# A change to a kernel

A Trainium2 kernel in raw Bass. Each change is traced through the code before it is run; then its result is given, and at the end why.

## The inputs

From the reference program:

~~~python
D_MODEL = 2048
BATCH = 1
SEQ = 512
DEPTH = 2
GRID_W = 64
CTX_LEN = 256
HEAD_DIM = 128
HALF_DIM = HEAD_DIM // 2
AXIS_FREQS = HEAD_DIM // 4
ROPE_THETA = 10000.0
N_HEADS_A = 8
N_KV_A = 2
N_HEADS_B = 8
N_KV_B = 2
G_A = N_HEADS_A // N_KV_A
G_B = N_HEADS_B // N_KV_B
Q_BLOCK = 128
WINDOW = 128
BAND = Q_BLOCK + 2 * WINDOW
ATTN_SCALE = HEAD_DIM ** -0.5
NEG_INF = -1e30
Q_W = (N_HEADS_A + N_HEADS_B) * HEAD_DIM
KV_A_W = N_KV_A * HEAD_DIM
KV_B_W = N_KV_B * HEAD_DIM
KV_W = 2 * KV_A_W + 2 * KV_B_W
ATTN_WIDTH = Q_W
EVEN_IN = Q_W + KV_W + ATTN_WIDTH
POOL_WIDTH = D_MODEL
POOL_SIZES = (2, 4, 8, 16)
N_POOL_GROUPS = len(POOL_SIZES)
POOL_GROUP = POOL_WIDTH // N_POOL_GROUPS
ODD_IN = 2 * POOL_WIDTH
EPS = 1e-6
N_EVEN = (DEPTH + 1) // 2
N_ODD = DEPTH // 2
DEPTH_2 = 1
SB_HEADS = D_MODEL // (2 * HEAD_DIM)
RET_HEADS = D_MODEL // (2 * HEAD_DIM)
SB_WIDTH = SB_HEADS * HEAD_DIM
RET_WIDTH = RET_HEADS * HEAD_DIM
MIX_WIDTH = SB_WIDTH + RET_WIDTH
RET_CHUNK = 128
def setup_inputs(seed=0):
    out = dict(first_inputs(seed))
    for name, value in second_inputs(seed + 1).items():
        if name != "x":
            out[name + "_2"] = value
    return out
def setup_inputs(seed=0):
    import zlib
    import numpy as np
    out = dict(_drawn_inputs(seed))
    spreads = {}
    factors = {'ev_pre_g': 2.772,
     'ev_post_g': 3.002,
     'ev_q_norm': 8.0,
     'ev_k_norm': 8.0,
     'ev_sink': 8.0,
     'od_post_g': 3.659,
     'norm_gain_2': 4.48,
     'sb_q_gain_2': 8.0,
     'sb_k_gain_2': 8.0,
     'ret_norm_gain_2': 8.0}
    for name, (base, spread) in spreads.items():
        noise = np.random.default_rng([zlib.crc32(name.encode()), seed]).standard_normal(out[name].shape)
        drawn = base * np.exp(spread * noise) if base else spread * noise
        out[name] = __import__('jax').numpy.asarray(drawn.astype(out[name].dtype))
    for name, factor in factors.items():
        out[name] = (out[name] * factor).astype(out[name].dtype)
    return out
~~~

## The kernel

This version passes the check below. Parts that the changes do not touch are left out, as marked.

~~~python
from contextlib import ExitStack
import concourse.bass as bass
from concourse import mybir
F32 = mybir.dt.float32
F32R = mybir.dt.float32r
ALU = mybir.AluOpType
ACT = mybir.ActivationFunctionType
AX_X = mybir.AxisListType.X
P = 128
D = 2048
KT = 16
SEQ = 512
CTX = 256
EPS = 1e-6
SCALE = 128.0 ** -0.5
NAT_LOG_EXP = 6
INPUTS = [
    "x", "c", "ctx", "c_ctx", "ev_mod_w", "ev_mod_b", "ev_pre_g", "ev_post_g", "ev_w_in", "ev_q_norm",
    "ev_k_norm", "ev_sink", "ev_w_out", "od_mod_w", "od_mod_b", "od_pre_g", "od_post_g", "od_w_in",
    "od_pool_w", "od_pool_scale", "od_w_out", "c_2", "w_ada_2", "b_ada_2", "norm_gain_2", "w_in_2",
    "sb_q_gain_2", "sb_k_gain_2", "ret_norm_gain_2", "w_out_2",
]
TABLES = ["t_sq", "t_mask", "t_sb", "t_r4", "t_rope_a", "t_rope_b", "t_rcnt", "t_decay"]
class Line:
    def __init__(self, sem):
        self.sem, self.n, self.ops = sem, 0, []
    def do(self, fn, after=(), sig=True):
        if sig:
            self.n += 1
        self.ops.append((fn, [m for m in after if m is not None], self.sem if sig else None, 1))
        return (self.sem, self.n) if sig else None
    def dma(self, out, in_, slot, after=()):
        slot.n += 16
        self.ops.append((lambda e: e.dma_start(out, in_), [m for m in after if m is not None], slot.sem, 16))
        return (slot.sem, slot.n)
    def emit(self, eng):
        seen = {}
        for fn, after, sem, by in self.ops:
            for s, v in after:
                if seen.get(s.name, 0) < v:
                    eng.wait_ge(s, v)
                    seen[s.name] = v
            ins = fn(eng)
            if sem is not None:
                ins.then_inc(sem, by)
class Slot:
    def __init__(self, sem):
        self.sem, self.n = sem, 0
def program(nc, T, out):
    with ExitStack() as ctx:
        build(nc, ctx, T, out)
def build(nc, ctx, T, out):
    base = nc.sbuf_base
    end = nc.sbuf_usable_end
    arena = ctx.enter_context(nc.sbuf_tensor("arena", [P, (end - base) // 4 - 64], F32))
    del arena
    top = [(base + 63) // 64 * 64]
    def place(name, shape, dt, at=None):
        size = 4
        for s in shape[1:]:
            size *= s
        if at is None:
            at = top[0]
            top[0] += (size + 31) // 32 * 32
            assert top[0] <= end - 32, (name, top[0], end)
        return nc.alloc_sbuf_tensor_at(name, list(shape), dt, offset=at), at
    def sem(name):
        return ctx.enter_context(nc.semaphore(name))
    def slot(name):
        return Slot(sem(name))
    HHI, _ = place("HHI", [P, KT, SEQ], F32R)
    HLO, _ = place("HLO", [P, KT, SEQ], F32R)
    Y, y0 = place("Y", [P, KT, SEQ], F32)
    CLO, _ = place("CLO", [P, KT, CTX], F32R, y0)
    NR, NS = 3, 3
    RAW = [place(f"RAW{i}", [P, 4, 256], F32)[0] for i in range(NR)]
    WHI = [place(f"WHI{i}", [P, 4, 256], F32R)[0] for i in range(NS)]
    WLO = [place(f"WLO{i}", [P, 4, 256], F32R)[0] for i in range(NS)]
    MRAW = [place(f"MRAW{i}", [P, 4, 256], F32)[0] for i in range(2)]
    MACC = [place(f"MACC{i}", [P, 256], F32)[0] for i in range(2)]
    SQ2 = [place(f"SQ{i}", [P, SEQ], F32)[0] for i in range(2)]
    TM, _ = place("TM", [P, SEQ], F32)
    TY, _ = place("TY", [P, SEQ], F32)
    TT_, _ = place("TT", [P, SEQ], F32)
    IDN, _ = place("IDN", [P, P], F32)
    ONE, _ = place("ONE", [P, P], F32)
    CS, _ = place("CS", [P, SEQ], F32)
    SN, _ = place("SN", [P, SEQ], F32)
    MK, _ = place("MK", [P, 3, P], F32)
    COL, _ = place("COL", [P, 304], F32)
    MOD, _ = place("MOD", [P, 3, 48], F32)
    MODX, _ = place("MODX", [P, 32], F32)
    SC, _ = place("SC", [P, 48], F32)
    SM, _ = place("SM", [P, 64], F32)
    s0 = top[0]
    room = end - 32 - s0
    def scratch(name, shape, dt, off):
        size = 4
        for s in shape[1:]:
            size *= s
        assert off + size <= room, (name, off, size, room)
        return place(name, shape, dt, s0 + off)[0]
    K1 = 1024
    PR = [scratch(f"PR{i}", [P, P], F32, 46 * K1 - 1536 + i * 512) for i in range(3)]
    XN = [scratch(f"XN{i}", [P, D], F32, 16 * K1 + i * 8 * K1) for i in range(3)]
    CT = scratch("CT", [P, KT, CTX], F32, 0)
    KTA = scratch("KTA", [P, 4, 768], F32, 0)
    VV = scratch("VV", [P, 6, 512], F32, 12 * K1)
    PB = [scratch(f"PB{i}", [P, 768], F32, 24 * K1 + i * 3 * K1) for i in range(2)]
    PT = scratch("PT", [P, 6, SEQ], F32, 30 * K1)
    CHI = scratch("CHI", [P, KT, CTX], F32R, 24 * K1)
    ROW = [scratch(f"ROW{i}", [4, 256], F32, 40 * K1 + i * K1) for i in range(2)]
    SCR = scratch("SCR", [P, KT, 4], F32R, 42 * K1)
    SC4 = scratch("SC4", [P, KT, 4], F32, 42 * K1 + 256)
    SACC = scratch("SACC", [P, SEQ], F32, 44 * K1)
    XR = scratch("XR", [P, KT, SEQ], F32, 0)
    UP = [scratch(f"UP{i}", [P, 4, 544], F32, i * 8704) for i in range(3)]
    PHI = scratch("PHI", [P, 4, SEQ], F32R, 26112)
    PLO = scratch("PLO", [P, 4, SEQ], F32R, 26112 + 8192)
    RC = scratch("RC", [P, SEQ], F32, 26112 + 16384)
# ... lines 121 to 123 left out
    SPH = scratch("SPH", [P, 1280], F32R, 24 * K1)
    SPL = scratch("SPL", [P, 1280], F32R, 29 * K1)
    DK = scratch("DK", [P, SEQ], F32, 24 * K1)
    LS = scratch("LS", [P, SEQ], F32, 34 * K1)
    LSB = scratch("LSB", [P, SEQ], F32, 36 * K1)
    WB = [scratch(f"WB{i}", [P, SEQ], F32, 38 * K1 + i * 2 * K1) for i in range(2)]
    TA = [scratch(f"TA{i}", [P, SEQ], F32, 42 * K1 + i * 2 * K1) for i in range(2)]
    TRIR = scratch("TRIR", [P, P], F32R, 46 * K1)
    ONER = scratch("ONER", [P, P], F32R, 46 * K1 + 512)
    def bank(name, n=512):
        return ctx.enter_context(nc.psum_tensor(name, [P, n], F32))
    G = [[bank("G0"), bank("G1")], [bank("G2"), bank("G3")]]
    S = bank("S", 1024)
    TB = bank("TB")
    OB = bank("OB")
    pe, act, dve, pool, sp = (Line(sem(n)) for n in ("s_pe", "s_act", "s_dve", "s_pool", "s_sp"))
# ... lines 140 to 151 left out
    XS = nc.dram_tensor("x_spill", [P, KT, SEQ], F32)
    XO = [scratch(f"XO{i}", [P, SEQ], F32, 32 * K1 + i * 2 * K1) for i in range(4)]
    ofree = [None] * 4
    def write_out(q, x_free):
        cnt = 0
        for i in range(4):
            bank_, key = ((TB, "tb"), (OB, "ob"))[i % 2]
            for j in range(4):
                k = 4 * q + j
                m = tr(bank_[:, j * P:(j + 1) * P], Y[:, k, i * P:(i + 1) * P], [y_marks[k], tmp[key]], sig=j == 3)
            tmp[key] = (vcopy if i % 2 else acopy)(XO[i][:, :], bank_[:, :], [m, ofree[i]] + x_free)
            ofree[i] = pool.dma(out[0, i * P:(i + 1) * P, 512 * q:512 * q + 512], XO[i][:, :], s_out[i],
                                [tmp[key]])
            yield
    def emit_all():
        with nc.Block() as block:
            @block.sync
            def _(eng):
                sp.emit(eng)
            @block.gpsimd
            def _(eng):
                pool.emit(eng)
                for s in s_out + s_raw + s_mraw:
                    eng.wait_ge(s.sem, s.n)
                eng.wait_ge(s_spill.sem, s_spill.n)
            @block.scalar
            def _(eng):
                act.emit(eng)
            @block.vector
            def _(eng):
                dve.emit(eng)
            @block.tensor
            def _(eng):
                pe.emit(eng)
    def mm(o, l, r, start, stop, after=(), sig=False):
        return pe.do(lambda e: e.matmul(o, l, r, start=start, stop=stop, skip_group_check=True), after, sig)
    def tr(o, i, after=(), sig=False):
        return pe.do(lambda e: e.transpose(o, i, IDN[:, :]), after, sig)
    def af(o, i, f, after=(), bias=0.0, scale=1.0, acc=None):
        if acc is None:
            return act.do(lambda e: e.activation(o, i, f, bias=bias, scale=scale), after)
        return act.do(lambda e: e.activation(o, i, f, bias=bias, scale=scale, accum_out=acc), after)
    def acopy(o, i, after=(), scale=1.0):
        return act.do(lambda e: e.activation(o, i, ACT.Copy, scale=scale), after)
    def tt(o, a, b, op, after=()):
        return dve.do(lambda e: e.tensor_tensor(o, a, b, op), after)
    def ts(o, a, s1, s2, op0, op1, after=()):
        if op1 is None:
            return dve.do(lambda e: e.tensor_scalar(o, a, s1, None, op0), after)
        return dve.do(lambda e: e.tensor_scalar(o, a, s1, s2, op0, op1), after)
    def stt(o, a, s, b, op0, op1, after=()):
        return dve.do(lambda e: e.scalar_tensor_tensor(out=o, in0=a, scalar=s, in1=b, op0=op0, op1=op1), after)
    def vcopy(o, i, after=()):
        return dve.do(lambda e: e.tensor_copy(o, i), after)
    def vset(o, v, after=()):
        return dve.do(lambda e: e.memset(o, v), after)
    def f(t):
        return t.bitcast(F32)
    MUL, ADD, SUB, MAX, MIN = ALU.mult, ALU.add, ALU.subtract, ALU.max, ALU.min
    def weight(w, n0, nk=KT, k0=0):
        return [w[(k0 + c) * P:(k0 + c + 4) * P, n0:n0 + 256].rearrange("(t p) n -> p t n", p=P)
                for c in range(0, nk, 4)]
    def out_units(w):
        a, b = weight(w, 0), weight(w, 256)
        return [a[:3] + b[:3] + a[3:] + b[3:]] + [weight(w, 256 * i) for i in range(2, 8)]
# ... lines 217 to 240 left out
    def load_next():
        i = at["load"]
        if i < len(chunks):
            loaded[i] = sp.dma(RAW[i % NR][:, :, :], chunks[i], s_raw[i % NR], [raw_free[i % NR]])
            at["load"] += 1
    def split_next():
        i = at["split"]
        if i < len(chunks):
            r, s = i % NR, i % NS
            a = acopy(WHI[s][:, :, :], RAW[r][:, :, :], [loaded[i], split_free[s]])
            b = tt(WLO[s][:, :, :], RAW[r][:, :, :], f(WHI[s][:, :, :]), SUB, [a])
            raw_free[r] = b
            split[i] = (a, b)
            at["split"] += 1
            load_next()
    background = []
    def step(gens):
        for g in list(gens):
            try:
                next(g)
            except StopIteration:
                if g in background:
                    background.remove(g)
    def finish(g):
        if g in background:
            for _ in g:
                pass
            background.remove(g)
    bank_free = [[None, None], [None, None]]
    gates = [[], []]
    def gated(pair):
        while gates[pair]:
            finish(gates[pair].pop())
    def unit(work):
        u = at["unit"]
        at["unit"] += 1
        nch = len(units[u])
        at["pair"] += nch // 8 + 1
        done = None
        for c in range(nch):
            i = at["use"]
            at["use"] += 1
            while at["split"] < min(i + NS, len(chunks)) and at["split"] <= i:
                split_next()
            s = i % NS
            after = list(split[i])
            done = work(4 * c, WHI[s], WLO[s], c == 0, c == nch - 1, after)
            split_free[s] = done
            while at["split"] < min(i + NS, len(chunks)):
                split_next()
            step([mods])
        return done
    def gemm(hi, lo, ready, extra=None):
        pair = at["pair"] % 2
        gated(pair)
        banks, free = G[pair], bank_free[pair]
        def work(k0, wh, wl, first, last, after):
            done = None
            for nt in range(2):
                cols = slice(nt * P, nt * P + P)
                for j in range(4):
# ... lines 302 to 310 left out
                    mm(o, a, lo[:, k, :], False, False)
                    done = mm(o, b, hi[:, k, :], False, end, sig=(fin or end) and extra is None)
                    if extra is not None:
                        eo, ehi, elo, eready, efree = extra
                        w = [m for m in eready[k]]
                        if first and j == 0 and nt == 0:
# ... lines 317 to 345 left out
                    if k == 0:
                        w = w + [bank_free[pair][nt]]
                    o = G[pair][nt][:, :]
                    end = k == 15
                    mm(o, wh[:, j, cols], hi[:, k, :], k == 0, False, w)
                    mm(o, wh[:, j, cols], lo[:, k, :], False, False)
                    done = mm(o, wl[:, j, cols], hi[:, k, :], False, end, sig=end or (nt == 1 and j == 3))
                    if end:
                        ends[u].append(done)
                    if j % 2:
                        step(background)
            return done
        unit(work)
        return [((first_pair + u) % 2, G[(first_pair + u) % 2], ends[u]) for u in range(2)]
    def gemm_tok(tiles, outs, frees):
        def work(k0, wh, wl, first, last, after):
            done = None
            for i, (hi, lo, ready) in enumerate(tiles):
                for j in range(4):
                    k = k0 + j
                    w = after + [m for m in ready[k]]
                    begin = first and j == 0 and i % 2 == 0
                    if begin:
                        w = w + [frees[i // 2]]
                    mm(outs(i), hi(k), wh[:, j, :], begin, False, w)
                    mm(outs(i), lo(k), wh[:, j, :], False, False)
                    done = mm(outs(i), hi(k), wl[:, j, :], False, last and j == 3,
                              sig=i == len(tiles) - 1 and j == 3)
                step(background)
            return done
        return unit(work)
    sp.dma(IDN[:, :], T["t_sq"][0], s_cst)
    m_cst = sp.dma(ONE[:, :], T["t_sq"][1], s_cst)
    z0 = vset(PR[1][:, :], 0.0)
    z1 = vset(PR[2][:, :], 0.0)
    def params(pr, r, src, n, after=()):
        return (sp if pr else act).dma(PR[pr][r:r + n, :], src.rearrange("(t p) -> t p", p=P), s_par, after)
    params(0, 0, T["c"][0], 16)
    params(0, 16, T["c_ctx"], 16)
    params(0, 32, T["c_2"][0], 16)
    params(0, 48, T["ev_pre_g"][0], 16)
    params(0, 64, T["ev_post_g"][0], 16)
    params(0, 80, T["od_pre_g"][0], 16)
    params(0, 96, T["od_post_g"][0], 16)
    params(0, 112, T["norm_gain_2"][0], 16)
    params(1, 0, T["od_pool_scale"][0], 16, [z0, z1])
    params(1, 16, T["ret_norm_gain_2"][0], 8)
    params(1, 24, T["ev_q_norm"][0], 1)
    params(1, 25, T["ev_k_norm"][0], 1)
    params(1, 26, T["sb_q_gain_2"][0], 1)
    params(1, 27, T["sb_k_gain_2"][0], 1)
    params(1, 32, T["ev_mod_b"][0], 48)
    params(1, 80, T["od_mod_b"][0], 48)
    params(2, 0, T["b_ada_2"][0], 48)
    sp.dma(SM[0:4, 40:42], T["t_r4"], s_par)
    m_par = act.dma(SM[0:1, 0:8], T["ev_sink"], s_par)
    m_xn = [pool.dma(XN[i][:, :], T["ctx"][0, i * P:(i + 1) * P, :], s_xn[i]) for i in range(2)]
    m_xn.append(pool.dma(XN[2][:, :], T["x"][0, 0:P, :], s_xn[2]))
    m_rope = pool.dma(CS[:, :], T["t_rope_a"][0], s_rope)
    m_rope = pool.dma(SN[:, :], T["t_rope_a"][1], s_rope)
    m_mk = pool.dma(MK[:, 0:2, :], T["t_mask"].rearrange("a p n -> p a n"), s_tri)
    act.do(lambda e: e.add_instruction(mybir.InstLoadActFuncSet(
        act_func_set_id=NAT_LOG_EXP, name=nc.get_next_instruction_name(),
        engine=mybir.EngineType.Activation, ins=[], outs=[])), (), False)
    tr(TB[:, 0:P], PR[0][:, :], [m_cst, m_par])
    tr(TB[:, P:2 * P], PR[1][:, :])
    tr(TB[:, 2 * P:3 * P], PR[2][:, :])
    m_t = mm(TB[:, 384:392], ONE[0:1, :], SM[0:1, 0:8], True, True, sig=True)
    m_col = vcopy(COL[:, :], TB[:, 0:304], [m_t])
    m_snk = ts(SM[:, 8:16], TB[:, 384:392], -1.0, None, MUL, None, [m_t])
    m_snk = ts(SM[:, 16:24], TB[:, 384:392], 1.0, None, MUL, None, [m_snk])
    a1 = af(SC[:, :], COL[:, 0:48], ACT.Abs, [m_col])
    a1 = af(SC[:, :], SC[:, :], ACT.Exp, [a1], scale=-1.0)
    a1 = af(SC[:, :], SC[:, :], ACT.Ln, [a1], bias=1.0)
    d1 = stt(SC[:, :], COL[:, 0:48], 0.0, SC[:, :], MIN, SUB, [a1])
    a1 = af(SC[:, :], SC[:, :], ACT.Exp, [d1])
    m_sc = tt(SC[:, :], COL[:, 0:48], SC[:, :], MUL, [a1])
    scv = SC[:, :].rearrange("p (v k) -> p k v", k=KT)[:, :, 0:2]
    z2 = vset(SC4[:, :, :], 0.0, [m_col])
    z2 = vcopy(SC4[:, :, 0:2], scv, [z2, m_sc])
    a1 = acopy(SCR[:, :, 0:2], scv, [m_sc])
    m_scr4 = tt(SCR[:, :, 2:4], scv, f(SCR[:, :, 0:2]), SUB, [a1, z2])
    tmp = {"sq": [None, None], "chain": None, "tb": m_snk, "ob": None}
    def rstd(n, bank_ap, m_stat, count, extra=()):
        m = ts(TM[:, 0:n], bank_ap, 1.0 / count, EPS, MUL, ADD, [m_stat, tmp["chain"]] + list(extra))
        a = af(TY[:, 0:n], TM[:, 0:n], ACT.Ln, [m])
        a = af(TY[:, 0:n], TY[:, 0:n], ACT.Exp, [a], scale=-0.5)
        b = tt(TT_[:, 0:n], TY[:, 0:n], TY[:, 0:n], MUL, [a])
        b = stt(TT_[:, 0:n], TT_[:, 0:n], -0.5, TM[:, 0:n], MUL, MUL, [b])
        b = stt(TY[:, 0:n], TT_[:, 0:n], 1.5, TY[:, 0:n], ADD, MUL, [b])
        return m, b
    nat = [("c", 0), ("c", 1)] + [("x", i) for i in range(4)]
    xs = {}
    def x_prep():
        ring = [None] * 3
        bank2, key = [TB, OB], ["tb", "ob"]
        cnt = 0
        for n, (what, i) in enumerate(nat):
            r = n % 3
            if n >= 3:
                m_xn.append(pool.dma(XN[r][:, :], T["x"][0, i * P:(i + 1) * P, :], s_xn[r], [ring[r]]))
            for q in range(4):
                b = cnt % 2
                for j in range(4):
                    k = 4 * q + j
                    m = tr(bank2[b][:, j * P:(j + 1) * P], XN[r][:, k * P:(k + 1) * P],
                           [m_xn[n], tmp[key[b]], m_cst], sig=j == 3)
                dst = (CT if what == "c" else Y)[:, 4 * q:4 * q + 4, i * P:(i + 1) * P]
                src = bank2[b][:, :].rearrange("p (j n) -> p j n", j=4)
                if b:
                    tmp["ob"] = vcopy(dst, src, [m])
                else:
                    tmp["tb"] = acopy(dst, src, [m])
                cnt += 1
                if q % 2:
                    yield
            ring[r] = m
        both = [tmp["tb"], tmp["ob"]]
        xs["in"] = [m]
        xs["spill"] = pool.dma(XS.ap(), Y[:, :, :], s_spill, both)
        for name, tiles, n, bank_, key_ in (("x", Y, SEQ, TB, "tb"), ("c", CT, CTX, OB, "ob")):
            m = None
            for k in range(KT):
                m = stat_tile(tiles, n, k, both, bank_, tmp[key_])
                if k % 2:
                    yield
            tmp[key_], y_ = rstd(n, bank_[:, 0:n], m, D)
            yield
            for k in range(KT):
                if name == "x":
                    d = tt(Y[:, k, :], Y[:, k, :], TY[:, 0:n], MUL, [y_, xs["spill"]])
                else:
                    d = tt(CT[:, k, :], CT[:, k, :], TY[:, 0:n], MUL, [y_])
                if k % 2:
                    yield
            tmp["chain"] = d
            xs[name] = d
        yield
    def stat_tile(tiles, n, k, ready, bank, free):
        s = k % 2
        a = af(SQ2[s][:, 0:n], tiles[:, k, 0:n], ACT.Square, list(ready) + [tmp["sq"][s]])
        m = mm(bank[:, 0:n], ONE[:, :], SQ2[s][:, 0:n], k == 0, k == KT - 1, [a, free], sig=True)
        tmp["sq"][s] = m
        return m
    h_ready, hc_ready = [None] * KT, [None] * KT
    def split_tile(k, src, n, gain, shift, hi, lo, after, ready):
        s = k % 2
        d = ts(SQ2[s][:, 0:n], src, gain, shift, MUL, ADD, [tmp["sq"][s]] + list(after))
        a = act.do(lambda e: e.activation(hi, src, ACT.Identity, bias=shift, scale=gain), list(after))
        d = tt(lo, SQ2[s][:, 0:n], f(hi), SUB, [d, a])
        tmp["sq"][s] = d
        ready[k] = [d]
        return d
    ev_mw = T["ev_mod_w"][0]
    rings, rsem, rfree = RAW + MRAW, s_raw + s_mraw, [None] * 5
    order = [nb for i in range(8) for nb in (i, 8 + i)]
    jobs0 = [(nb, c) for nb in order for c in range(4)]
    arrived, parts0, sfree0 = {}, {}, [None] * NS
    rows_free, cols_free, row_m = [None, None], [None, None], {}
    mfree = [None, None]
    def direct(i):
        return i % 2 == 0
    nsplit = [0]
    def mod_load(i):
        if i < len(jobs0):
            nb, c = jobs0[i]
            arrived[i] = sp.dma(rings[i % 5][:, :, :], weight(ev_mw, 256 * nb)[c], rsem[i % 5], [rfree[i % 5]])
    def mod_split(i):
        if i < len(jobs0) and not direct(i):
            r, q = i % 5, nsplit[0] % NS
            nsplit[0] += 1
            a = acopy(WHI[q][:, :, :], rings[r][:, :, :], [arrived[i], sfree0[q]])
            b = tt(WLO[q][:, :, :], rings[r][:, :, :], f(WHI[q][:, :, :]), SUB, [a])
            parts0[i] = (q, b)
            rfree[r] = b
    def mod_cols(n):
        nb, b, a = row_m.pop(n)
        o = G[1][b]
        for nt in range(2):
            m = mm(o[:, 2 * nt:2 * nt + 2], ROW[b][:, nt * P:(nt + 1) * P], SM[0:4, 40:42], nt == 0, nt == 1,
                   [a, cols_free[b], m_par], sig=nt == 1)
        rows_free[b] = m
        v = o[:, 0:4].rearrange("p (n v) -> p v n", v=2)
        d = tt(MOD[:, 0, 2 * nb:2 * nb + 2], v[:, 0, :], COL[:, 160 + 2 * nb:162 + 2 * nb], ADD, [m, m_col])
        d = tt(MODX[:, 2 * nb:2 * nb + 2], v[:, 1, :], COL[:, 160 + 2 * nb:162 + 2 * nb], ADD, [m, d])
        cols_free[b] = d
        if nb >= 8:
            k = 2 * nb - 16
            d = stt(MOD[:, 0, 16 + k:18 + k], MOD[:, 0, 16 + k:18 + k], 1.0, COL[:, 48 + k:50 + k], ADD, MUL, [d])
            d = stt(MODX[:, 16 + k:18 + k], MODX[:, 16 + k:18 + k], 1.0, COL[:, 48 + k:50 + k], ADD, MUL, [d])
            queue.extend([(k, d), (k + 1, d)])
    queue = []
    def h_tile():
        k, d = queue.pop(0)
        m = split_tile(k, Y[:, k, :], SEQ, MOD[:, 0, 16 + k:17 + k], MOD[:, 0, k:k + 1], HHI[:, k, :],
                       HLO[:, k, :], [d, xs["x"]], h_ready)
        split_tile(k, CT[:, k, :], CTX, MODX[:, 16 + k:17 + k], MODX[:, k:k + 1], CHI[:, k, :], CLO[:, k, :],
                   [d, xs["c"], m] + xs["in"], hc_ready)
# ... lines 544 to 549 left out
    for i, (nb, c) in enumerate(jobs0):
# ... lines 551 to 568 left out
        if c == 3:
            a = acopy(ROW[b][:, :], row, [m, rows_free[b]])
            mfree[b] = a
            row_m[n] = (nb, b, a)
        if c == 1 and n > 0:
            mod_cols(n - 1)
        for _ in range(2):
# ... lines 576 to 578 left out
    for _ in prep:
# ... lines 580 to 594 left out
    def mod_stream():
# ... lines 596 to 598 left out
        turn = 0
        for name, w, layer, c0, nb0, nb1, bias in mod_jobs:
            for nb in range(nb0, nb1):
                d = None
                acc = MACC[turn % 2]
                for c in range(4):
# ... lines 605 to 611 left out
                    for j in range(4):
                        col = SC[:, c0 + 4 * c + j:c0 + 4 * c + j + 1]
                        if c == 0 and j == 0:
                            d = ts(acc[:, :], MRAW[r][:, j, :], col, None, MUL, None, [m_l, m_sc, free[turn % 2]])
                        else:
                            d = stt(acc[:, :], MRAW[r][:, j, :], col, acc[:, :], MUL, ADD, [m_l, d])
                    mraw_free[r] = d
                last = (name, nb, layer, bias, acc, d)
                turn += 1
        yield
        yield
        mod_reduce(*last)
        yield
    def mod_reduce(name, nb, layer, bias, acc, d):
        mm(TB[:, 0:1], acc[:, 0:P], ONE[:, 0:1], True, True, [d, tmp["tb"]])
        m = mm(TB[:, 1:2], acc[:, P:2 * P], ONE[:, 0:1], True, True, sig=True)
        v = tt(MOD[:, layer, 2 * nb:2 * nb + 2], TB[:, 0:2], COL[:, bias + 2 * nb:bias + 2 * nb + 2], ADD, [m])
        tmp["tb"] = v
        mod_done[(name, nb)] = v
        return m
# ... lines 632 to 635 left out
    m_hc = hc_ready[KT - 1][0]
    def norm_rope(src, dst, n, gcol, rope, after, fin):
        a = af(SQ2[1][:, 0:n], src, ACT.Square, list(after) + [tmp["sq"][1]])
        yield
        if gcol is not None:
# ... lines 641 to 645 left out
            yield
            d = stt(TM[:, 0:n], src, gcol, TY[:, 0:n], MUL, MUL, [y])
            cur = TM[:, 0:n]
            tmp["chain"] = d
        else:
            tmp["sq"][1] = a
            cur, d = src, a
        if rope:
            h = 64
            cl = cur
            d1 = tt(TT_[h:P, 0:n], cl[0:h, :], SN[0:h, 0:n], MUL, [d, m_rp[0], tmp["chain"]] + list(after))
            d2 = tt(TT_[0:h, 0:n], cl[h:P, :], SN[h:P, 0:n], MUL, [d1])
            d3 = tt(dst, cur, CS[:, 0:n], MUL, [d2])
            d4 = tt(dst, dst, TT_[:, 0:n], ADD, [d3])
        else:
            d4 = vcopy(dst, cur, [d])
        tmp["chain"] = d4
        fin.append(d4)
        yield
    def run(g):
        for _ in g:
            pass
# ... lines 668 to 675 left out
    for side in range(2):
        pair, banks, done = gemm(HHI, HLO, h_ready, (ctx_place, CHI, CLO, hc_ready, tmp["ob"]))
        ev = []
        for nt in range(2):
            kh = 2 * side + nt
            a = acopy(KTA[:, kh, 0:SEQ], banks[nt][:, :], [done[1]] + scr_free)
            bank_free[pair][nt] = a
            a2 = acopy(KTA[:, kh, SEQ:768], ctx_place(nt), [done[1]])
            tmp["ob"] = a2
            ev.append((kh, a, a2))
        parts = []
        for kh, a, a2 in ev:
            if side == 0:
                parts.append(chain([
                    norm_rope(KTA[:, kh, 0:SEQ], KTA[:, kh, 0:SEQ], SEQ, COL[:, 153:154], True, [a], kv_marks),
                    norm_rope(KTA[:, kh, SEQ:768], KTA[:, kh, SEQ:768], CTX, COL[:, 153:154], False, [a2],
                              kv_marks)]))
            else:
                parts.append(norm_rope_copy(norm_rope, KTA, kh, SQ2, tmp, a, kv_marks, vcopy))
        task = chain(parts)
        background.append(task)
        pair = at["pair"] % 2
# ... lines 698 to 701 left out
        for i, b in enumerate([G[pair][0], G[pair][1], OB]):
            a = acopy(VV[:, 2 * i:2 * i + 2, side * 256:side * 256 + 256],
                      b[:, :].rearrange("p (t n) -> p t n", t=2), [done] + scr_free)
            if i < 2:
# ... lines 706 to 712 left out
    def score_rows(h, q, qt, ready):
# ... lines 714 to 724 left out
        else:
# ... lines 726 to 730 left out
            if qt > 0:
                m = tt(S[:, lo_:lo_ + P], S[:, lo_:lo_ + P], MK[:, 0, :], ADD, [m, m_mk])
            if qt < 3:
                m = tt(S[:, 384:512], S[:, 384:512], MK[:, 1, :], ADD, [m, m_mk])
            jobs = [(t0 + j, lo_ + j * P) for j in range(nb)] + [(4, 512), (5, 640)]
        m_q = (pe.sem, pe.n)
        i = 24 + 4 * (buf["nm"] % 4)
        buf["nm"] += 1
        nm, rs = SM[:, i:i + 1], SM[:, i + 1:i + 2]
        src = S[:, lo_:768]
        d = dve.do(lambda e: e.tensor_reduce(nm, src, AX_X, MAX, negate=True), [m])
        if band:
            d = ts(nm, nm, SM[:, h:h + 1], None, MIN, None, [d, m_snk])
# ... lines 744 to 749 left out
        else:
            d = a
        d = dve.do(lambda e: e.reciprocal(rs, rs), [d])
        m_p = ts(PB[b][:, lo_:768], PB[b][:, lo_:768], rs, None, MUL, None, [d])
        return (qt, b, jobs, m_p), m_q
    def spread(qt, b, part, m_p, final, bank, key):
# ... lines 756 to 765 left out
        for x2, j, n in runs:
            dst = PT[:, j:j + n, qt * P:(qt + 1) * P]
            src = bank[:, x2 * P:(x2 + n) * P].rearrange("p (j n) -> p j n", j=n)
            tmp[key] = acopy(dst, src, [mt, buf["pt"], tmp[key]])
        return tmp[key]
    def values(h, last):
        band = h >= 8
        kv = (h // 4) if not band else 2 + (h - 8) // 4
        vcol = slice(kv * P, kv * P + P)
        for n, j in enumerate([4, 5, 0, 1, 2, 3]):
            c = slice(0, 512) if j > 3 or not band else slice(max(0, j - 1) * P, min(4, j + 2) * P)
            m = mm(OB[:, c], VV[:, j, vcol], PT[:, j, c], n == 0, n == 5, last, sig=n == 5)
        buf["pt"] = m
        return m
    def silu_pair(k0, pair, banks, done, after, col=None):
        t = SQ2[0][:, :]
        for nt in range(2):
            k, z, dst = k0 + nt, banks[nt][:, :], Y[:, k0 + nt, :]
            a = af(t, z, ACT.Abs, [done[nt], tmp["sq"][0]])
            a = af(t, t, ACT.Exp, [a], scale=-1.0)
            a = af(t, t, ACT.Ln, [a], bias=1.0)
            d = stt(t, z, 0.0, t, MIN, SUB, [a])
            yield
            yield
            a = af(t, t, ACT.Exp, [d])
            if col is None:
                d = tt(dst, z, t, MUL, [a] + after)
            else:
                d = stt(dst, z, col(k), t, MUL, MUL, [a] + after)
            tmp["sq"][0] = d
            z_marks[k] = bank_free[pair][nt] = d
# ... lines 797 to 799 left out
    def silu(*args):
        g = silu_pair(*args)
        gates[args[1]].append(g)
        background.append(g)
    QR = scratch("QR", [P, 2, SEQ], F32, 42 * K1)
# ... lines 805 to 808 left out
    def pair_task(p, qm):
# ... lines 810 to 821 left out
        def plan(t, fn):
            events.setdefault(t, []).append(fn)
        def rows(t, n):
            i, qt = divmod(n, 4)
            task_rows.append(n)
            (qt, b, jobs, m_p), qr_free[i] = score_rows(2 * p + i, i, qt, ready[i])
            two = len(jobs) > 4
            plan(t + 4, lambda: spread(qt, b, jobs[:4], m_p, not two, TB, "tb"))
            if two:
                plan(t + 5, lambda: spread(qt, b, jobs[4:], m_p, True, OB, "ob"))
            if qt == 3:
                plan(t + 6, lambda: pv(t + 6, 2 * p + i))
        def pv(t, h):
            m = values(h, [tmp["tb"], tmp["ob"]])
            plan(t + 1, lambda: gate_y(h, m))
        def gate_y(h, m):
            tmp["ob"] = tt(Y[:, h, :], OB[:, :], Y[:, h, :], MUL, [m, z_marks[h]])
            y_marks[h] = tmp["ob"]
# ... lines 840 to 842 left out
        while events:
# ... lines 844 to 846 left out
            yield
    m_qs = ts(COL[:, 152:153], COL[:, 152:153], SCALE, None, MUL, None, [m_col])
    task = None
    for p in range(8):
# ... lines 851 to 853 left out
        while task is not None and task in background and len(task_rows) < 8 * p:
            step(background)
        qm = []
        for nt in range(2):
            a = acopy(QR[:, nt, :], banks[nt][:, :], [done[nt], qr_free[nt], m_ctx_read], scale=SCALE if p >= 4 else 1.0)
            bank_free[pair][nt] = a
            qm.append(a)
# ... lines 861 to 864 left out
    def project_out(post, gate, m_gate, x_free):
# ... lines 866 to 868 left out
        def split_y(k):
            a = acopy(HHI[:, k, :], Y[:, k, :], [y_marks[k], m_h_read_[0]])
            d = tt(HLO[:, k, :], Y[:, k, :], f(HHI[:, k, :]), SUB, [a])
            ready[k] = [d]
        def tail():
            for g in list(background):
                finish(g)
            for k in range(12, KT):
                split_y(k)
            free = x_free()
            for q in range(4):
                back.append(pool.dma(XR[:, 4 * q:4 * q + 4, :], XS.ap()[:, 4 * q:4 * q + 4, :], s_back[q], free))
        def evacuate(u, pair, banks, done):
            all_split = ready[-1][0]
            for nt in range(2):
                k = 2 * u + nt
                if post:
                    a2 = af(SQ2[nt][:, :], banks[nt][:, :], ACT.Square, [done[nt], tmp["sq"][nt], *(acc[-1:] if u == 1 else ())])
                    a = act.do(lambda e, k=k, b=banks[nt]: e.activation(Y[:, k, :], b[:, :], ACT.Copy,
                                                                        scale=gate(k)),
                               [done[nt], all_split, m_gate()])
                    bank_free[pair][nt] = a
                    y_marks[k] = a
                    if u < 7:
                        if k == 0:
                            p_ = pool.do(lambda e: e.tensor_copy(SACC[:, :], SQ2[0][:, :]), [a2] + x_free())
                        else:
                            p_ = pool.do(lambda e, nt=nt: e.tensor_tensor(SACC[:, :], SACC[:, :], SQ2[nt][:, :],
                                                                          ADD), [a2, acc[-1]])
                        acc.append(p_)
                        tmp["sq"][nt] = p_
                    else:
                        if nt == 0:
                            mm(OB[:, :], ONE[:, :], SACC[:, :], True, False, [acc[-1], tmp["ob"]])
                        stat.append(mm(OB[:, :], ONE[:, :], SQ2[nt][:, :], False, nt == 1, [a2], sig=True))
                        tmp["sq"][nt] = stat[-1]
                else:
                    d = stt(Y[:, k, :], banks[nt][:, :], gate(k), XR[:, k, :], MUL, ADD,
                            [done[nt], m_gate(), all_split, back_marks[k // 4]])
                    bank_free[pair][nt] = d
# ... lines 909 to 925 left out
    update = []
    def update_x(k0):
            y_ = update[-1]
            for k in (k0, k0 + 1):
                d = tt(Y[:, k, :], Y[:, k, :], TY[:, :], MUL, [y_, y_marks[k]])
                if (k % 8 in (0, 2, 4, 6, 7) or k % 4 == 1) and k < 14:
                    y_marks[k] = pool.do(lambda e, k=k: e.tensor_tensor(Y[:, k, :], Y[:, k, :], XR[:, k, :], ADD),
                                         [d, back_marks[k // 4]])
                else:
                    y_marks[k] = tt(Y[:, k, :], Y[:, k, :], XR[:, k, :], ADD, [d, back_marks[k // 4]])
            tmp["chain"] = d
    m_h_read_ = [m_h_read]
    gcol = {}
    def need_mods(name, nb):
        while (name, nb) not in mod_done:
            next(mods)
        return mod_done[(name, nb)]
# ... lines 943 to 945 left out
    def next_layer(layer, gain, after_x):
        pairs = [SQ2, [TM, TT_]]
        free = [list(tmp["sq"]), [tmp["chain"], tmp["chain"]]]
        for k in range(0, KT, 2):
            s = k // 2 % 2
            a, b = pairs[s]
            for later in ([0, 2] if k == 0 else [k + 2] if k + 2 < KT else []):
                update_x(later)
            marks = y_marks
            a1 = af(a[:, :], Y[:, k, :], ACT.Square, [marks[k], free[s][0]])
            a2 = af(b[:, :], Y[:, k + 1, :], ACT.Square, [marks[k + 1], free[s][1]])
            d = tt(a[:, :], a[:, :], b[:, :], ADD, [a2])
            m_s = mm(OB[:, :], ONE[:, :], a[:, :], k == 0, k == KT - 2, [d, tmp["ob"]], sig=True)
            free[s] = [m_s, m_s]
        tmp["sq"] = [m_s, m_s]
        tmp["chain"] = m_s
        sp_ = pool.dma(XS.ap(), Y[:, :, :], s_spill, y_marks + [(b.sem, b.n) for b in s_back])
        m1, y_ = rstd(SEQ, OB[:, :], m_s, D)
        tmp["ob"] = m1
        g = stt(MOD[:, layer, 16:32], MOD[:, layer, 16:32], 1.0, gain, ADD, MUL, [after_x])
        ready = [None] * KT
        last = []
        def tile(k):
            if k < KT:
                s = k % 2
                d = scaled[k] = stt(SQ2[s][:, :], Y[:, k, :], MOD[:, layer, 16 + k:17 + k], TY[:, :], MUL, MUL,
                                    [y_, g, tmp["sq"][s]])
                rounded[k] = act.do(lambda e: e.activation(HHI[:, k, :], SQ2[s][:, :], ACT.Identity,
                                                           bias=MOD[:, layer, k:k + 1]), [d, m_h_read_[0]])
            if k > 0:
                j = k - 1
                d = stt(HLO[:, j, :], SQ2[j % 2][:, :], MOD[:, layer, j:j + 1], f(HHI[:, j, :]), ADD, SUB,
                        [rounded[j]])
                tmp["sq"][j % 2] = d
                ready[j] = [d]
                m_h[0] = tmp["chain"] = d
        scaled, rounded = {}, {}
        def rest():
            for k in range(9, KT + 1):
                tile(k)
                yield
        for k in range(9):
            tile(k)
        background.append(rest())
        return sp_, ready
    m_h = [None]
    m = need_mods("od", 15)
    m_spill, h_ready = next_layer(1, COL[:, 80:96], m)
    pad = [pool.do(lambda e, i=i: e.memset(UP[i][:, :, :], 0.0), y_marks) for i in range(3)]
    up_free = [None]
    ph_free = [None]
    pooled = [None]
    m_scr = y_marks[KT - 1]
    n_rc = [None]
    def pool_group(g, ev):
        rc = pool.dma(RC[:, :], T["t_rcnt"][g], s_rc, [n_rc[0], m_scr])
        cur = 0
        lo_, hi_ = 1, 544
        d = tt(UP[1][:, :, 1:544], UP[0][:, :, 0:543], UP[0][:, :, 1:544], ADD, ev + [up_free[0]])
        cur = 1
        yield
        sh = 1
        for lv in range(g):
            nxt = 2 if cur == 1 else 1
            a, b = lo_ + sh, hi_ - sh
            d = pool.do(lambda e, n_=nxt, c_=cur, a=a, b=b, sh=sh: e.tensor_tensor(
                UP[n_][:, :, a:b], UP[c_][:, :, a - sh:b - sh], UP[c_][:, :, a + sh:b + sh], ADD), [d])
            lo_, hi_ = a, b
            sh *= 2
            cur = nxt
            yield
        o = 2 if cur == 1 else 1
        dst = UP[o][:, :, 16:528]
        for j in range(4):
            d = tt(dst[:, j, :], UP[cur][:, j, 16:528], RC[:, :], MUL, [d, rc])
        n_rc[0] = d
        d = tt(dst, dst, UP[0][:, :, 16:528], SUB, [d])
        yield
        a = acopy(PHI[:, :, :], dst, [d, ph_free[0]])
        d = tt(PLO[:, :, :], dst, f(PHI[:, :, :]), SUB, [a])
        up_free[0] = d
        pooled[0] = d
        yield
    for g in range(4):
        ev = []
        for u in range(2):
            pair, banks, done = gemm(HHI, HLO, h_ready)
            for nt in range(2):
                a = acopy(UP[0][:, 2 * u + nt, 16:528], banks[nt][:, :], [done[nt], pad[2], up_free[0]])
                bank_free[pair][nt] = a
                ev.append(a)
        task = pool_group(g, [ev[-1]])
        background.append(task)
        for u in range(2):
            pair, banks, done = gemm(HHI, HLO, h_ready)
            silu(4 * g + 2 * u, pair, banks, done, [m_spill, m_h[0]], lambda k: COL[:, 128 + k:129 + k])
        m_h_read_[0] = done[1]
        finish(task)
        for u in range(2):
            pair, banks, done = gemm(PHI, PLO, [[pooled[0]]] * 4)
            for nt in range(2):
                k = 4 * g + 2 * u + nt
                gated(0)
                gated(1)
                d = tt(Y[:, k, :], banks[nt][:, :], Y[:, k, :], MUL, [done[nt], z_marks[k]])
                bank_free[pair][nt] = d
                y_marks[k] = d
        ph_free[0] = done[1]
    m = need_mods("od", 23)
    m_gate1 = tt(MOD[:, 1, 32:48], MOD[:, 1, 32:48], COL[:, 96:112], MUL, [m])
    project_out(True, lambda k: MOD[:, 1, 32 + k:33 + k], lambda: m_gate1, lambda: [ph_free[0], up_free[0]])
    m = need_mods("w2", 15)
    m_spill, h_ready = next_layer(2, COL[:, 112:128], m)
# ... lines 1059 to 1062 left out
    m_scr = y_marks[KT - 1]
    m_sg = ts(COL[:, 154:155], COL[:, 154:155], SCALE, None, MUL, None, [m_col])
    bf = {"q": [m_scr, m_scr], "k": [m_scr, m_scr], "v": [m_scr, m_scr], "ls": [None, None],
          "sp": None, "w": [None, None], "dk": None, "ta": [None, None], "s": [buf["s"], buf["s"]],
          "n": 0, "wn": 0, "sn": 0}
    LS2 = [LS, LSB]
    OFF = {3: 0, 2: 128, 1: 384, 0: 768}
    m_tri = acopy(TRIR[:, :], MK[:, 0, :], [m_tri])
    m_oner = acopy(ONER[:, :], ONE[:, :], [m_scr])
    def stick_z(h, b, i, kt, vm):
        q, k_ = Q2[b][:, i, :], K2[b][:, i, :]
# ... lines 1074 to 1076 left out
        Z = S[:, sb_ * 512 + c0:sb_ * 512 + 512]
        m = mm(Z, k_[:, c0:c0 + P], q[:, c0:SEQ], True, True, [bf["s"][sb_]] + vm, sig=True)
        ls, spt, ta = LS2[sb_][:, c0:SEQ], TA[1][:, c0:SEQ], TA[0][:, c0:SEQ]
        hi, lo = SPH[:, OFF[kt]:OFF[kt] + n], SPL[:, OFF[kt]:OFF[kt] + n]
        a = af(ta, Z, ACT.Abs, [m, bf["ta"][0], m_scr])
        a = af(ta, ta, ACT.Exp, [a], scale=-1.0)
        a = af(ta, ta, ACT.Ln, [a], bias=1.0)
        d2 = stt(spt, Z, 0.0, ta, MAX, ADD, [a, bf["ta"][1], m_zero])
        d3 = tt(TA[1][:, c0:c0 + P], TA[1][:, c0:c0 + P], MK[:, 1, :], MUL, [d2, m_tri])
        ah = acopy(hi, spt, [d3, bf["sp"]])
        d = stt(ls, Z, 0.0, ta, MIN, SUB, [a, bf["ls"][sb_]])
        bf["s"][sb_] = d
        bf["ta"][0] = d
        d4 = tt(LS2[sb_][:, c0:c0 + P], LS2[sb_][:, c0:c0 + P], MK[:, 2, :], ADD, [d])
        d3 = tt(lo, spt, f(hi), SUB, [ah])
        bf["ta"][1] = d3
        stick[kt] = (d3, d4)
    def stick_w(h, b, i, kt):
# ... lines 1095 to 1099 left out
        C = TB[:, c0:SEQ]
# ... lines 1101 to 1106 left out
        if kt == 0:
            bf["sp"] = mc
        d = tt(ls, ls, C, SUB, [mc, d4])
        tmp["tb"] = d
        wi = sb_
        if kt == 3:
            z = vset(WB[wi][:, 0:c0], 0.0, [bf["w"][wi], m_scr])
        else:
            z = None
        a = af(WB[wi][:, c0:SEQ], ls, ACT.Exp, [d, bf["w"][wi], z, m_scr])
        bf["ls"][sb_] = a
        stick[kt] = a
    def stick_v(h, b, i, kt, vmk):
        c0 = 0 if kt == 3 else kt * P
        v = V2[b]
        mo = mm(OB[:, c0:SEQ], v[:, kt, i * P:(i + 1) * P], WB[kt % 2][:, c0:SEQ], kt == 3, kt == 0,
                [stick[kt], tmp["ob"], vmk], sig=True)
        bf["w"][kt % 2] = mo
        if kt == 0:
            readers.append(mo)
            tmp["ob"] = tt(Y[:, h, :], OB[:, :], Y[:, h, :], MUL, [mo, z_marks[h]])
            y_marks[h] = tmp["ob"]
# ... lines 1129 to 1138 left out
        def first(plan):
            t = 0
            for i in range(2):
                for kt in (3, 2, 1, 0):
                    plan(t + 6, lambda i=i, kt=kt: stick_v(2 * p + i, b, i, kt, vmk))
                    plan(t + 4, lambda i=i, kt=kt: stick_w(2 * p + i, b, i, kt))
                    t += 4
            t = 0
            for i in range(2):
                for kt in (3, 2, 1, 0):
                    plan(t, lambda i=i, kt=kt: stick_z(2 * p + i, b, i, kt, f1))
                    t += 4
        yield
        for _ in timed_fwd(first):
            yield
        bf["q"][b] = bf["k"][b] = bf["v"][b] = readers[-1]
    def timed_fwd(first):
        events = {}
        first(lambda t, fn: events.setdefault(t, []).append(fn))
        t = 0
        while events:
            for fn in events.pop(t, []):
                fn()
            t += 1
            yield
    def norm_rope_plain(t, gcol_, after, fin):
        a = af(SQ2[1][:, :], t, ACT.Square, list(after) + [tmp["sq"][1]])
        yield
        yield
# ... lines 1168 to 1171 left out
        yield
        d = stt(t, t, gcol_, TY[:, :], MUL, MUL, [y])
        tmp["chain"] = d
        fin.append(d)
        yield
    def rope_only(t, after, fin):
        h = 64
        d1 = tt(TT_[h:P, :], t[0:h, :], SN[0:h, :], MUL, [tmp["chain"], m_rp[0]] + list(after))
        d2 = tt(TT_[0:h, :], t[h:P, :], SN[h:P, :], MUL, [d1])
        yield
        d3 = tt(t, t, CS[:, :], MUL, [d2])
        d4 = tt(t, t, TT_[:, :], ADD, [d3])
        tmp["chain"] = d4
        fin.append(d4)
        yield
        yield
    def ret_z(h, b, i, kt, vm, dk):
        c0 = kt * P
        sb_ = kt % 2
        Z = S[:, sb_ * 512 + c0:sb_ * 512 + 512]
        m = mm(Z, K2[b][:, i, c0:c0 + P], Q2[b][:, i, c0:SEQ], True, True, [bf["s"][sb_]] + vm, sig=True)
        d = tt(WB[sb_][:, c0:SEQ], Z, DK[:, 0:SEQ - c0], MUL, [m, dk, bf["w"][sb_]])
        bf["s"][sb_] = d
        stick[kt] = d
        if kt == 3:
            bf["dk"] = d
    def ret_v(h, b, i, kt, vmk):
        c0 = kt * P
        mo = mm(OB[:, c0:SEQ], V2[b][:, kt, i * P:(i + 1) * P], WB[kt % 2][:, c0:SEQ], kt == 0, kt == 3,
                [stick[kt], tmp["ob"], vmk], sig=True)
        bf["w"][kt % 2] = mo
        if kt == 3:
            readers.append(mo)
            stick["o"] = acopy(LS[:, :], OB[:, :], [mo, bf["ls"][0]])
            tmp["ob"] = stick["o"]
    def ret_mean():
        m = mm(TB[:, :], ONE[:, :], LS[:, :], True, True, [stick["o"], tmp["tb"]], sig=True)
        d = stt(LS[:, :], TB[:, :], -1.0 / 128, LS[:, :], MUL, ADD, [m])
        tmp["tb"] = d
        stick["c"] = af(SQ2[1][:, :], LS[:, :], ACT.Square, [d, tmp["sq"][1]])
    def ret_norm(h):
        m = mm(TB[:, :], ONE[:, :], SQ2[1][:, :], True, True, [stick["c"], tmp["tb"]], sig=True)
        tmp["sq"][1] = m
        m_, y = rstd(SEQ, TB[:, :], m, 128)
        tmp["tb"] = m_
        d = stt(LS[:, :], LS[:, :], COL[:, 144 + h:145 + h], TY[:, :], MUL, MUL, [y])
        tmp["chain"] = d
        d = tt(Y[:, 8 + h, :], LS[:, :], Y[:, 8 + h, :], MUL, [d, z_marks[8 + h]])
        bf["ls"][0] = d
        y_marks[8 + h] = d
# ... lines 1222 to 1224 left out
        def load(h):
            dks[h] = pool.dma(DK[:, :], T["t_decay"][h], s_dk, [bf["dk"] or readers[-1]])
# ... lines 1227 to 1234 left out
        def first(plan):
            for i in range(2):
                h, t = 2 * p + i, 20 * i
                for kt in range(4):
                    plan(t + 2 * kt + 3, lambda h=h, i=i, kt=kt: ret_v(h, b, i, kt, vmk))
                for kt in range(4):
                    plan(t + 2 * kt, lambda h=h, i=i, kt=kt: ret_z(h, b, i, kt, f1, dks[h]))
                if i == 0:
                    plan(t + 7, lambda h=h: load(h + 1))
                plan(t + 12, ret_mean)
                plan(t + 15, lambda h=h: ret_norm(h))
        for _ in timed_fwd(first):
# ... lines 1247 to 1251 left out
    for n in range(8):
        b = n % 2
        sides = []
        for what, dst in (("q", Q2[b]), ("k", K2[b])):
            pair, banks, done = gemm(HHI, HLO, h_ready)
            ms = []
            for nt in range(2):
                a = acopy(dst[:, nt, :], banks[nt][:, :], [done[nt], bf[what][b]])
                bank_free[pair][nt] = a
                ms.append(a)
# ... lines 1262 to 1284 left out
    emit_all()
def chain(gens):
    for g in gens:
        for _ in g:
            yield
def norm_rope_copy(norm_rope, KTA, kh, SQ2, tmp, a, marks, vcopy):
    for _ in norm_rope(KTA[:, kh, 0:SEQ], KTA[:, kh, 0:SEQ], SEQ, None, True, [a], marks):
        yield
# ... lines 1293 to 1303 left out
    def rope(ang):
        c, s = np.cos(ang).T, np.sin(ang).T
        return np.stack([np.concatenate([c, c]), np.concatenate([s, -s])]).astype(f4)
# ... lines 1307 to 1319 left out
def kernel(**inputs):
# ... lines 1321 to 1326 left out
    for name in INPUTS + TABLES:
        a = np.ascontiguousarray(const[name] if name in const else inputs[name])
        arrays[f"in_{name}"] = a
        T[name] = nc.dram_tensor(f"in_{name}", a.shape, F32, kind="ExternalInput").ap()
    out = nc.dram_tensor("out_x", (1, SEQ, D), F32, kind="ExternalOutput").ap()
# ... lines 1332 to 1335 left out
~~~

## The check

Each version is built for the chip and then run in the instruction-level simulator with its race detector on. The run must end, and the outputs must be finite and agree with the reference within bounds. A version can fail by a data race, a semaphore race, a deadlock, NaN or inf, wrong values, a read of memory that it has not written, or a refusal by the build. The simulator fills memory that was never written with NaN and refuses most reads of bytes that still belong to an earlier tile.

## Change 1, to the kernel above

~~~diff
--- before.py
+++ after.py
@@ -376,6 +376,7 @@
         return unit(work)
     sp.dma(IDN[:, :], T["t_sq"][0], s_cst)
     m_cst = sp.dma(ONE[:, :], T["t_sq"][1], s_cst)
+    m_eps = vset(SM[:, 50:51], EPS)
     z0 = vset(PR[1][:, :], 0.0)
     z1 = vset(PR[2][:, :], 0.0)
     def params(pr, r, src, n, after=()):
@@ -428,12 +429,13 @@
     tmp = {"sq": [None, None], "chain": None, "tb": m_snk, "ob": None}
     def rstd(n, bank_ap, m_stat, count, extra=()):
         m = ts(TM[:, 0:n], bank_ap, 1.0 / count, EPS, MUL, ADD, [m_stat, tmp["chain"]] + list(extra))
-        a = af(TY[:, 0:n], TM[:, 0:n], ACT.Ln, [m])
-        a = af(TY[:, 0:n], TY[:, 0:n], ACT.Exp, [a], scale=-0.5)
-        b = tt(TT_[:, 0:n], TY[:, 0:n], TY[:, 0:n], MUL, [a])
+        a = act.do(lambda e: e.activation(TY[:, 0:n], bank_ap, ACT.Ln, bias=SM[:, 50:51], scale=1.0 / count),
+                   [m_stat, tmp["chain"], m_eps] + list(extra))
+        a2 = af(TY[:, 0:n], TY[:, 0:n], ACT.Exp, [a, m], scale=-0.5)
+        b = tt(TT_[:, 0:n], TY[:, 0:n], TY[:, 0:n], MUL, [a2])
         b = stt(TT_[:, 0:n], TT_[:, 0:n], -0.5, TM[:, 0:n], MUL, MUL, [b])
         b = stt(TY[:, 0:n], TT_[:, 0:n], 1.5, TY[:, 0:n], ADD, MUL, [b])
-        return m, b
+        return a, b
     nat = [("c", 0), ("c", 1)] + [("x", i) for i in range(4)]
     xs = {}
     def x_prep():
@@ -504,7 +506,7 @@
     rows_free, cols_free, row_m = [None, None], [None, None], {}
     mfree = [None, None]
     def direct(i):
-        return i % 2 == 0
+        return i % 4 != 9
     nsplit = [0]
     def mod_load(i):
         if i < len(jobs0):
@@ -981,10 +983,10 @@
                 m_h[0] = tmp["chain"] = d
         scaled, rounded = {}, {}
         def rest():
-            for k in range(9, KT + 1):
+            for k in range(5, KT + 1):
                 tile(k)
                 yield
-        for k in range(9):
+        for k in range(5):
             tile(k)
         background.append(rest())
         return sp_, ready
@@ -1004,6 +1006,7 @@
         d = tt(UP[1][:, :, 1:544], UP[0][:, :, 0:543], UP[0][:, :, 1:544], ADD, ev + [up_free[0]])
         cur = 1
         yield
+        yield
         sh = 1
         for lv in range(g):
             nxt = 2 if cur == 1 else 1
@@ -1013,16 +1016,22 @@
             lo_, hi_ = a, b
             sh *= 2
             cur = nxt
-            yield
+            for _ in range(4):
+                yield
         o = 2 if cur == 1 else 1
         dst = UP[o][:, :, 16:528]
         for j in range(4):
             d = tt(dst[:, j, :], UP[cur][:, j, 16:528], RC[:, :], MUL, [d, rc])
         n_rc[0] = d
         d = tt(dst, dst, UP[0][:, :, 16:528], SUB, [d])
-        yield
-        a = acopy(PHI[:, :, :], dst, [d, ph_free[0]])
-        d = tt(PLO[:, :, :], dst, f(PHI[:, :, :]), SUB, [a])
+        for _ in range(5):
+            yield
+        for j in range(4):
+            a = acopy(PHI[:, j, :], dst[:, j, :], [d, ph_free[0]])
+            b = tt(PLO[:, j, :], dst[:, j, :], f(PHI[:, j, :]), SUB, [a])
+            if j % 2:
+                yield
+        d = b
         up_free[0] = d
         pooled[0] = d
         yield
~~~

### Trace

**Step 1. The hunks.**
- (a) A DVE memset puts EPS in `SM[:, 50:51]` and returns the mark `m_eps`.
- (b) In `rstd`, the `Ln` on ACT now reads `bank_ap` (TB or OB in PSUM) and writes TY. It no longer reads TM. The returned release mark changes from `m` (DVE) to `a` (ACT).
- (c) `direct(i)` changes from `i % 2 == 0` to `i % 4 != 9`. This touches RAW, MRAW, WHI, WLO, `parts0` and `sfree0`.
- (d) `next_layer` traces tiles 0..4 at once and tiles 5..16 in `rest()`. It touches SQ2, HHI, HLO and `ready`.
- (e) `pool_group` has more yields, and the PHI/PLO split runs per `j`.

**Step 2. (a) Who else writes column 50 of SM?** SM is [P, 64]. Printed uses are 0:8, 8:24, columns 24 + 4*(nm % 4) and the next (highest 37), and 40:42. Column 50 is clear of them. The memset fills all 128 partitions, and the new `Ln` waits on `m_eps`. It needs no new space. The add and multiply stay finite. Closed.

**Step 3. (b) Is the new ACT instruction legal, and are its values right?** The Trainium skill's ScalarE page gives `func(scale * in + bias)`, with a [128,1] pointer bias and PSUM reads allowed. `Ln(bank / count + EPS)` equals the old value up to rounding, and the following step still uses TM, so values hold. TM is read by DVE only, in order after `m`. The `Exp` waits on `[a, m]`. Closed.

**Step 4. (b) Can `Ln` overwrite TY while an old reader runs?** Formerly `a` came after `m`, hence after older DVE work. Now it waits on `tmp["chain"]` directly.
- In `x_prep`, chain is the last multiply by TY.
- In `next_layer`, chain is `m_s` on PE. That matmul waited on a DVE `tt` issued after the last `update_x`.
- In `tile`, the last HLO operation comes after every `scaled[k]`.
- In `norm_rope` and `ret_norm`, chain is the operation that reads TY, or one after it.

Closed for printed callers.

**Step 5. (b) What orders the two readers of the bank?** The DVE operation is `m = ts(TM, bank_ap, ..., [m_stat, chain])`. The ACT operation is the activation on the same `bank_ap` with `[m_stat, tmp["chain"], m_eps]`. Neither waits on the other.

First trip, "x" in `x_prep`: the bank is TB, n = 512, and `m_stat` is the k = 15 matmul. `m_eps` finished long before and chain is None. One PE increment therefore releases both engines onto the same 2 KiB bank in all four quadrants. By the formulas in the Trainium skill's VectorE page, the DVE read lasts about (120+512)/0.96 = 658 ns and the ACT read about (172+512)/1.2 = 570 ns. They overlap.

The Trainium skill's PSUM page says that a ScalarE read with a VectorE read on one bank and quadrant raises `PSUM_COLLISION`, and that colliding readers mostly get wrong data. The old code serialized this, because only DVE touched the bank. This is a bank conflict from the first `rstd` on.

**Step 6. (b) Does the returned mark still release the bank?** Callers store it, as in `tmp[key_], y_ = rstd(...)`, `tmp["tb"] = m_` and `tmp["ob"] = m1`. The next PE writer then waits on ACT's `a`, which says nothing about DVE's `m`. Whether another wait covers `m` depends on the caller.
- `next_layer`: the next printed OB matmuls carry a later DVE mark, or a later mark that descends from one. Covered.
- `ret_norm` to `ret_mean`: `stick["o"]` is an ACT copy that waited on `bf["ls"][0]`, a DVE mark after `m`. Covered.
- `mod_reduce`: it writes `TB[:, 0:1]` after `[d, tmp["tb"]]`, where `d` is taken when the column block ends and the reduce comes after later yields. A `norm_rope` in `background` can run its `rstd` in between, so `d` may be older than `m`. The weight-split marks PE has met are also up to two chunks old. If that `rstd` used TB, PE may write while DVE still reads. The lines of `norm_rope` that pick the bank are left out, so this remains a possible second hole.

**Step 7. (c) Does `direct` leave a consumer without data?** `i % 4` is 0..3 and never 9, so every job is direct. `mod_split` returns at once, `nsplit` stays 0, and no `parts0` entry is made. The branch for direct jobs is left out. Formerly c = 0 and c = 2 took it, and now c = 1 and c = 3 do too. `sfree0` staying None matches WHI/WLO not having been used there. Nothing printed shows a fault.

**Step 8. (d) Is `ready[k]` filled before `gemm` reads it?** `tile(k)` fills `ready[k-1]`, so tiles 0..4 fill 0..3, exactly chunk 0. Chunk 1 needs 4..7, which takes four background steps during chunk 0 to have all of them beforehand. `gemm_two` prints `if j % 2: step(background)`. The corresponding lines of `gemm` are left out. At four steps per chunk, tiles 5..8, 9..12 and 13..16 fill 4..7, 8..11 and 12..15 in time. At fewer, a None would stop the build. The printed lines do not settle it. The SQ2 rotation keeps `tmp["sq"][s]` from tile to tile, which is correct at any split point.

**Step 9. (e) Pool group.** Extra yields change only the trace position, and `finish(task)` drains the task before `gemm(PHI, PLO, ...)`. For j = 0, 1, 2 and 3, each `b` waits on its `a`, and each `a` waits on the DVE `d` and `ph_free`. The last `b` is a DVE mark. As the count is ordered on that strict FIFO queue, it covers the earlier three, and each of those covers its ACT copy. `up_free` and `pooled` are therefore complete. RC is released by `n_rc` after its last read. Marks always name operations already traced, so no cycle arises. Closed.

**Step 10. Weighing.** Hunks (a) and (e) hold, while (c) and (d) rest on unseen lines. The earliest fault is in `rstd`: two engines read one PSUM bank on one release, in every call starting with `x_prep`. It is followed by a bank release that no longer includes the DVE read. The first depends on the checker counting read-with-read as a bank conflict, and the second on which waits cover `m`. Both are the same class. The forecast is a data race or PSUM bank conflict, with some room for a pass.

Verdict before the run: it fails with a data race (chance of passing: 30 in 100).

### Result

The version failed with a data race.

~~~text
PsumBankConflict: PSUM bank conflict (core 0): Activation READ(TB) and the earlier DVE READ(TB) both use PSUM bank 6, partitions 0-31, and nothing orders them: the earlier instruction is DVE instruction #30 and engine Activation is only synchronized with DVE instructions through #25.
Prior Instruction I-4747 : DVE TensorScalarPtr wait:S[s_pe]>=53 out=[dt.float32@TM_68_set:[[512, 128], [1, 512]]] in=[dt.float32@TB_set:[[512, 128], [1, 512]], 0.00048828125, 0.000001] op0=AluOpType.mult reverse0=False op1=AluOpType.add reverse1=False apply_transpose=False is_tensor_scalar_addr=False is_scalar_tensor_tensor=False is_tensor_tensor_scan=False negate_second_output=False  update:S[s_dve]++1
Current Instruction I-1611 : ACT Activation wait:S[s_pe]>=53 out=[dt.float32@TY_69_set:[[512, 128], [1, 512]]] in=[dt.float32@TB_set:[[512, 128], [1, 512]], dt.float32@SM_80_set+50:[[64, 128], [1, 1]], 0.00048828125, 0] func=ActivationFunctionType.Ln  update:S[s_act]++1
~~~

## Trying a fix

Step 5 found this fault. `S[s_pe]>=53` is its shared release: DVE #30 is `m`, reading TB, bank 6, while the Activation `Ln` is synchronized only through DVE #25. `Ln` must wait on `m`; the returned `a` then also covers step 6's bank release.

~~~diff
--- before.py
+++ after.py
@@ -431,5 +431,5 @@
         m = ts(TM[:, 0:n], bank_ap, 1.0 / count, EPS, MUL, ADD, [m_stat, tmp["chain"]] + list(extra))
         a = act.do(lambda e: e.activation(TY[:, 0:n], bank_ap, ACT.Ln, bias=SM[:, 50:51], scale=1.0 / count),
-                   [m_stat, tmp["chain"], m_eps] + list(extra))
+                   [m, m_stat, tmp["chain"], m_eps] + list(extra))
         a2 = af(TY[:, 0:n], TY[:, 0:n], ACT.Exp, [a, m], scale=-0.5)
         b = tt(TT_[:, 0:n], TY[:, 0:n], TY[:, 0:n], MUL, [a2])
~~~

Waiting on `m` puts the ACT read after the DVE read in every `rstd`, and `a` then releases the bank for both. `m` is traced earlier, so no cycle arises, and no space or count changes. The version was built and ran, so no missing `ready` entry stopped it. The left-out lines around `direct` keep some risk of a second, hidden fault, but a pass is much likelier. Chance of passing: 90 in 100.

The patched version passed the check.

The patched version passed, so the simulator met no second fault; it was not run on a chip. The patch cures the fault: `a` now follows both reads. It gives up the overlap of `Ln` with the DVE read. "`Ln` must wait on `m`" is too strong: one order is needed, and `m` waiting on `Ln`, with `m` returned, would serve too. Hunks (c) and (d) were not tested alone.

## Why change 1 failed

The rule is in the message and on the Trainium skill's PSUM page: two engines on one bank and quadrant must be ordered, reads included. The kernel before the change was protected because `Ln` read TM after `m`, so DVE alone read the bank in `rstd`. A chip could be harmed too: that page's measured outcome is status 1004. This kernel on a chip: not run.

The trace in hindsight. Step 5 decided it: right pair, bank, call and shared PE wait. Its durations recount to 658 ns and 570 ns.

Step 3's "TM is read by DVE only" holds for the value that `m` writes in `rstd`, but is false as a statement about TM in the whole kernel. In `next_layer`, `pairs = [SQ2, [TM, TT_]]` makes TM the operand `a` of a PE matmul in every second trip. The overwrite is still safe, since `m` waits on `tmp["chain"]`, there `m_s`.

The result settles step 10's doubt: the checker counts read with read. It does not settle step 6's possible early release of TB through `mod_reduce`, which rested on left-out lines of `norm_rope`. In the patched version the returned `a` follows `m`, so that release covers the DVE read as well. The patched version keeps hunks (c) and (d) unchanged, so the doubts of steps 7 and 8 about unseen lines did not come true in the build or the simulator.

To carry over. When a change moves an operand from an SBUF copy back to the PSUM bank it came from, check that the new reader is ordered against every other engine's access to the same bank and quadrant, reads included, and that the next writer there waits for all the reads, through the returned release mark or another wait.
